# A change to a kernel

A Trainium2 kernel in raw Bass. Each change is traced through the code before it is run; then its result is given, and at the end why.

## The inputs

From the reference program:

~~~python
D_MODEL = 1024
BATCH = 1
SEQ = 128
DEPTH = 2
DEC_BATCH = 1
DEC_SEQ = 512
PAST_LEN = 256
GRID_W = 64
N_EVEN = (DEPTH + 1) // 2
N_ODD = DEPTH // 2
N_MOD = 9
D_FF = 2816
EPS = 1e-6
ROPE_BASE = 10000.0
NEG = -1e30
MLA_HEADS = 8
MLA_NOPE = 64
MLA_ROPE = 32
MLA_QK = MLA_NOPE + MLA_ROPE
MLA_V = 64
MLA_Q_LORA = 256
MLA_KV_LORA = 128
M_HEADS = 4
M_DK = 64
M_DV = 128
M_CHUNK = 128
S_HEADS = 16
S_KV_HEADS = 4
S_GROUP = S_HEADS // S_KV_HEADS
S_HEAD_DIM = 64
S_WINDOW = 128
S_BLOCK = 128
DENSE_Q_BLOCK = 128
DENSE_SWEEP_KEYS = 2048
EVEN_SPLITS = (MLA_Q_LORA, MLA_KV_LORA, MLA_ROPE, M_HEADS * M_DK, M_HEADS * M_DK, M_HEADS * M_DV, M_HEADS * M_DV, 4 * M_HEADS)
EVEN_SPLIT_IDX = tuple(int(v) for v in np.cumsum(EVEN_SPLITS)[:-1])
EVEN_IN = sum(EVEN_SPLITS)
EVEN_MIX = MLA_HEADS * MLA_V + M_HEADS * M_DV
ODD_IN = (S_HEADS + 2 * S_KV_HEADS) * S_HEAD_DIM
ODD_MIX = S_HEADS * S_HEAD_DIM
kernel_name = 'hybrid_mla_mlstm_swa_flow_step'
~~~

The reference program's inputs, by name, type and shape:

~~~text
x_prompt: float32 [1, 128, 1024]
x_sample: float32 [1, 512, 1024]
cache_mla_ckv: float32 [1, 1, 256, 128]
cache_mla_krope: float32 [1, 1, 256, 32]
state_mlstm_C: float32 [1, 1, 2, 4, 64, 128]
state_mlstm_n: float32 [1, 1, 2, 4, 64]
state_mlstm_m: float32 [1, 1, 2, 4]
cache_swa_k: float32 [1, 1, 4, 256, 64]
cache_swa_v: float32 [1, 1, 4, 256, 64]
c: float32 [1, 1024]
c_ctx: float32 [1024]
ada_w: float32 [2, 1024, 9216]
ada_b: float32 [2, 9216]
norm_g: float32 [2, 6, 1024]
ffn_w_gate: float32 [2, 2, 1024, 2816]
ffn_w_up: float32 [2, 2, 1024, 2816]
ffn_w_down: float32 [2, 2, 2816, 1024]
even_w_in: float32 [1, 1024, 1968]
mla_g_qa: float32 [1, 256]
mla_g_kva: float32 [1, 128]
mla_w_qb: float32 [1, 256, 768]
mla_w_kvb: float32 [1, 128, 1024]
mlstm_gate_b: float32 [1, 16]
mlstm_g_out: float32 [1, 512]
even_w_out: float32 [1, 1024, 1024]
odd_w_in: float32 [1, 1024, 1536]
swa_sink: float32 [1, 16]
odd_w_out: float32 [1, 1024, 1024]
~~~

## The kernel

This version passes the check below. Parts that the changes do not touch are left out, as marked.

~~~python
from contextlib import ExitStack
import concourse.bass as bass
# ... lines 3 to 8 stand in the diff
P = 128
D = 1024
KT = D // P
CTX, LAT = 128, 512
T = CTX + LAT
TH = T // 2
PAST = 256
# ... lines 16 to 20 left out
MLA_HEADS, NOPE, ROPE, MLA_V, Q_LORA = 8, 64, 32, 64, 256
MLA_QK = NOPE + ROPE
M_HEADS, M_DK, M_DV = 4, 64, 128
CHUNKS = T // P
S_HEADS, KV_HEADS, HEAD = 16, 4, 64
KEYS = CTX + PAST + LAT
# ... lines 27 to 30 left out
def plan_stages():
# ... lines 32 to 38 left out
        order += [(f"gu{f}", FT, 8), (f"dn{f}", 8, 11)]
    for i, (name, blocks, tiles) in enumerate(order):
        stages[name] = dict(name=name, blocks=blocks, tiles=tiles, base=first,
# ... lines 42 to 56 stand in the diff
    with ExitStack() as ctx:
        def sb(name, shape, dt=F32):
            return ctx.enter_context(nc.sbuf_tensor(name, shape, dt))
        def sem(name):
            return ctx.enter_context(nc.semaphore(name))
        xT = sb("xT", [P, KT, T])
        w_raw = sb("w_raw", [P, 2, SLOT])
        w_hi = sb("w_hi", [P, 2, SLOT], F32R)
        w_lo = sb("w_lo", [P, 2, SLOT], F32R)
        ones = sb("ones", [P, P])
# ... lines 67 to 73 stand in the diff
        m_in = sb("m_in", [P, 8])
# ... lines 75 to 80 stand in the diff
                return scope.enter_context(nc.sbuf_tensor(name, shape, dt))
            cond = asb("cond", [P, KT, 2])
# ... lines 83 to 88 left out
        with ExitStack() as scope:
            def fsb(name, shape, dt=F32):
                return scope.enter_context(nc.sbuf_tensor(name, shape, dt))
            hx_hi = fsb("hx_hi", [P, KT, T], F32R)
            hx_lo = fsb("hx_lo", [P, KT, T], F32R)
# ... lines 94 to 102 left out
        with ExitStack() as scope:
            def esb(name, shape, dt=F32, s=scope):
                return s.enter_context(nc.sbuf_tensor(name, shape, dt))
# ... lines 106 to 112 left out
            with ExitStack() as even:
                pm = esb("pm", [P, 13, T], s=even)
# ... lines 115 to 129 stand in the diff
                    onehot = esb("onehot", [P, 8, P], s=ml)
                    rows3 = esb("rows3", [P, 3, T], s=ml)
                    acol = esb("acol", [P, CHUNKS, ROWS], s=ml)
# ... lines 133 to 141 left out
                    with ExitStack() as early:
                        rows = esb("rows", [P, 6, T], s=early)
                    hm = esb("hm", [P, M_HEADS, T], s=ml)
# ... lines 145 to 164 stand in the diff
        hi_done, lo_done, w_used = sem("hi_done"), sem("lo_done"), sem("w_used")
        act_chain, dve_chain, y_scaled = sem("act_chain"), sem("dve_chain"), sem("y_scaled")
        cond_act, cond_ready = sem("cond_act"), sem("cond_ready")
        row_ready, col_ready, mod_added, mods_ready = sem("row_ready"), sem("col_ready"), sem("mod_added"), sem("mods_ready")
        silu_done, mul_done, hhi_done, block_free = sem("silu_done"), sem("mul_done"), sem("hhi_done"), sem("block_free")
        sq_ready, ssq_done = sem("sq_ready"), sem("ssq_done")
        msq_ready, rstd_ready = sem("msq_ready"), sem("rstd_ready")
        x_ready, xsq_ready, xsq_used = sem("x_ready"), sem("xsq_ready"), sem("xsq_used")
        pre_ready, hxhi_ready, hx_ready = sem("pre_ready"), sem("hxhi_ready"), sem("hx_ready")
        out_stored = sem("out_stored")
        proj_done = sem("proj_done")
# ... lines 176 to 183 stand in the diff
        weigh_ready, gain_ready, state_ready = sem("weigh_ready"), sem("gain_ready"), sem("state_ready")
        numden_ready, head_done = sem("numden_ready"), sem("head_done")
        hm_sq, hm_sum, hm_rstd, hm_f, hm_hi, mix_ready = (sem("hm_sq"), sem("hm_sum"), sem("hm_rstd"), sem("hm_f"),
                                                         sem("hm_hi"), sem("mix_ready"))
        odd_swap, odd_rope = sem("odd_swap"), sem("odd_rope")
# ... lines 189 to 195 stand in the diff
            eng.wait_ge(chain, chained[chain.name])
        ada_w, ffn_gu, ffn_dn = io["ada_w"], io["ffn_gu"], io["ffn_dn"]
        def bank_pair(i):
            return ps[:, 2 * i:2 * i + 2, 0:TH]
        def halves(tile):
            return tile.rearrange("p (n t) -> p n t", n=2)
        def split_hi(act, c, slot, tiles, wait_used=True):
# ... lines 203 to 206 left out
        def split_lo(dve, c, slot, tiles, wait_used=True):
# ... lines 208 to 216 left out
        for layer in range(2):
# ... lines 218 to 233 left out
        def evacuated(i):
            a = sum(kind in BY_ACT for kind, _ in BUILD[:i])
            return a, i - a
# ... lines 237 to 416 stand in the diff
                    nc.tensor.matmul(ps[:, 4 + t % 4, :], swap_o[:], po[:, t, CTX:T], start=True,
                                     stop=True).then_inc(odd_swap, 1)
                for c in range(CHUNKS):
                    if c >= 4:
                        pe.wait_ge(odd_rope, 10 + c - 3)
# ... lines 422 to 426 left out
                pe.wait_ge(o_done, len(MLA_GROUPS) + len(SWA_GROUPS))
                return
            pe.wait_ge(lora_sq, 3)
            for j, (bank, first, last) in enumerate(((0, True, False), (0, False, True), (2, True, True))):
                for h in range(2):
# ... lines 432 to 439 stand in the diff
                if i >= 4:
                    a, d = evacuated(i - 3)
# ... lines 442 to 490 left out
            for i in range(2 * M_HEADS):
# ... lines 492 to 511 left out
                for c in range(CHUNKS):
                    cols = slice(c * P, (c + 1) * P)
# ... lines 514 to 528 left out
        def act_mixer(act, s):
            if s["layer"] == 1:
# ... lines 531 to 537 stand in the diff
            for j in range(3):
                nc.scalar.activation(y[:, j, :], pa[:, j, :], ACT.Square).then_inc(lora_sq, 1)
            act.wait_ge(lora_sum, 1)
            link(act, act_chain, nc.scalar.activation(halves(y[:, 3, :]), bank_pair(0), ACT.Ln, bias=eps_col[:, 0:1],
                                                      scale=1.0 / Q_LORA))
            link(act, act_chain, nc.scalar.activation(halves(y[:, 4, :]), bank_pair(1), ACT.Ln, bias=eps_col[:, 0:1],
                                                      scale=1.0 / P))
            nc.scalar.activation(y[:, 3:5, :], y[:, 3:5, :], ACT.Exp, scale=-0.5).then_inc(lora_rstd, 1)
            for i, (kind, h) in enumerate(BUILD):
# ... lines 547 to 549 left out
                pair = i % 4
                if kind in ("gi", "gf"):
                    j = int(kind == "gf")
                    ins = nc.scalar.copy(halves(tmp[0:ROWS, j, :]), ps[0:ROWS, 2 * pair:2 * pair + 2, 0:TH])
# ... lines 554 to 560 stand in the diff
            act.wait_ge(o_done, len(MLA_GROUPS))
            act.wait_ge(gate_rows, 1)
            link(act, act_chain, nc.scalar.activation(rows[0:ROWS, 5, :], rows[0:ROWS, 4, :], ACT.Abs))
            link(act, act_chain, nc.scalar.activation(rows[0:ROWS, 5, :], rows[0:ROWS, 5, :], ACT.Exp, scale=-1.0))
            nc.scalar.activation(rows[0:ROWS, 5, :], rows[0:ROWS, 5, :], ACT.Ln, bias=one_col[0:ROWS, 0:1]).then_inc(gate_act, 1)
            for c in range(CHUNKS):
                act.wait_ge(turn_ready, c + 1)
                pair = 2 * (c % 4)
# ... lines 569 to 583 left out
            for h in range(M_HEADS):
                act.wait_ge(hm_sum, h + 1)
                out = (decay, weigh, g_inter, floor_m)[h][:]
                link(act, act_chain, nc.scalar.activation(halves(out), bank_pair(h), ACT.Ln, bias=eps_col[:, 0:1],
                                                          scale=1.0 / M_DV))
                nc.scalar.activation(out, out, ACT.Exp, scale=-0.5).then_inc(hm_rstd, 1)
            for h in range(M_HEADS):
                act.wait_ge(hm_f, h + 1)
                nc.scalar.copy(hx_hi[:, 4 + h, :], hm[:, h, :]).then_inc(hm_hi, 1)
# ... lines 593 to 607 stand in the diff
                                               in1=y[:, 3, :], op0=ALU.mult, op1=ALU.mult).then_inc(lora_ready, 1)
            nc.vector.scalar_tensor_tensor(out=ckv_keys[:, 0:CTX], in0=pa[:, 2, 0:CTX], scalar=gains[:, 2:3],
# ... lines 610 to 616 stand in the diff
                link(dve, dve_chain, nc.vector.tensor_tensor(x, x, rope_e[rr, 0, :], ALU.mult))
                return nc.vector.tensor_tensor(x, x, y[rr, scratch, 0:LAT], ALU.add)
            for i, (kind, h) in enumerate(BUILD):
# ... lines 620 to 622 left out
                pair = i % 4
# ... lines 624 to 628 left out
                elif kind == "k":
                    ins = nc.vector.tensor_copy(kh[0:NOPE, h, :].rearrange("p (n t) -> p n t", n=2),
                                                ps[0:NOPE, 2 * pair:2 * pair + 2, 0:KEYS // 2])
# ... lines 632 to 637 stand in the diff
            B, A, M, G, F, SCR = range(6)
            nc.vector.tensor_scalar(rows[R, F, :], tmp[R, 1, :], row_bias[R, 1:2], None, ALU.add).then_inc(gate_rows, 1)
            link(dve, dve_chain, nc.vector.tensor_scalar(rows[R, A, :], tmp[R, 0, :], row_bias[R, 0:1], None, ALU.add))
# ... lines 641 to 649 left out
            def seen(row, d, c):
                if d == 0:
                    return rows[0:M_HEADS, row, c * P:(c + 1) * P], rows[0:M_HEADS, row, (c + 1) * P - 1:(c + 1) * P]
                part = rows[32:32 + M_HEADS, row, c * P:(c + 1) * P]
# ... lines 654 to 733 left out
            for h in range(M_HEADS):
# ... lines 735 to 738 left out
                nc.vector.tensor_tensor(hm[:, h, :], hm[:, h, :], pm[:, PM_O + h, :], ALU.mult).then_inc(hm_f, 1)
            for h in range(M_HEADS):
                dve.wait_ge(hm_hi, h + 1)
                nc.vector.tensor_tensor(hx_lo[:, 4 + h, :], hm[:, h, :], hx_hi[:, 4 + h, :].bitcast(F32),
                                        ALU.subtract).then_inc(mix_ready, 1)
        def sp_mixer_loads(sp, s):
# ... lines 745 to 762 stand in the diff
                sp.wait_ge(o_done, len(MLA_GROUPS))
                sp.dma_start(onehot[0:ROWS], io["onehot"]).then_inc(mix_loaded3, 16)
                sp.dma_start(state0[:], io["state0"]).then_inc(mix_loaded3, 16)
                sp.wait_ge(head_done, 8)
                sp.dma_start(io["out_state"], state_out[:]).then_inc(out_stored, 16)
                sp.dma_start(io["out_m"], m_in[0:ROWS, 6:7]).then_inc(out_stored, 16)
# ... lines 769 to 772 left out
        def _(sp):
# ... lines 774 to 815 left out
            for k in range(KT):
                sp.wait_ge(x_ready, KT * (len(SUBS) - 1) + k + 1)
                sp.dma_start(io["y"][:, k, :], xT[:, k, :]).then_inc(out_stored, 16)
            sp.wait_ge(out_stored, 16 * (KT + N_OUT))
# ... lines 820 to 825 stand in the diff
            nc.scalar.copy(cond_hl[:, :, 0:2], cond_silu[:]).then_inc(cond_act, 1)
            for q in range(2):
# ... lines 828 to 930 left out
        @block.vector
        def _(dve):
# ... lines 933 to 938 stand in the diff
                                    ALU.subtract).then_inc(cond_ready, 1)
            for q in range(2):
                split_lo(dve, q, q, 8, wait_used=False)
            def ada_group(g, par, last_tiles):
# ... lines 943 to 947 left out
                cols = ps[:, 2 + par, 0:8].rearrange("p (j c) -> p j c", c=2)
                nc.vector.tensor_tensor(mods[:, bass.ds(4 * g, 4), :], cols, ada_bias[:, bass.ds(4 * g, 4), :],
                                        ALU.add).then_inc(mod_added, 1)
            dve.wait_ge(in_loaded, CONSTS)
            with dve.Fori(0, 17) as i:
                for par in range(2):
                    ada_group(2 * i + par, par, 8)
# ... lines 955 to 961 stand in the diff
                        j = (layer * NMOD + 3 * sub + 1) * KT
                        last = nc.vector.scalar_tensor_tensor(out=mods[:, j:j + KT, ci], in0=mods[:, j:j + KT, ci],
# ... lines 964 to 966 left out
                        last = nc.vector.scalar_tensor_tensor(out=mods[:, j:j + KT, ci], in0=mods[:, j:j + KT, ci],
# ... lines 968 to 973 left out
            for si, s in enumerate(SUBS):
                n = si
                dve.wait_ge(rstd_ready, 2 * n + 1)
                def scaled(k):
                    if k >= 2:
                        dve.wait_ge(hx_ready, KT * n + k - 1)
                    for ci, (a, b) in enumerate(GROUPS):
                        last = nc.vector.scalar_tensor_tensor(out=tmp[:, k % 2, a:b], in0=xT[:, k, a:b],
# ... lines 982 to 1153 left out
                    pe.wait_ge(proj_done, 16 * s["layer"] + 2 * s["tiles_in"])
# ... lines 1155 to 1170 left out
def lay_out(inp):
# ... lines 1172 to 1260 left out
    w = f["odd_w_in"][0]
    wq = w[:, 0:D].reshape(D, S_HEADS, HEAD)[:, order].reshape(D, D)
# ... lines 1263 to 1269 stand in the diff
OUTS = {"y": (P, KT, T), "out_ckv": (P, CTX), "out_krope": (ROPE, CTX), "out_state": (P, 2, 2, 2 * P),
        "out_m": (ROWS, 1), "out_kv": (P, 4, CTX)}
# ... lines 1272 to 1280 left out
def kernel(**inputs):
# ... lines 1282 to 1285 left out
    io = {k[3:]: nc.dram_tensor(k, v.shape, mybir.dt.from_np(v.dtype), kind="ExternalInput").ap()
          for k, v in arrays.items()}
    for name, shape in OUTS.items():
        io[name] = nc.dram_tensor("res_" + name, shape, F32, kind="ExternalOutput").ap()
# ... lines 1290 to 1292 left out
~~~

## The check

Each version is built for the chip and then run in the instruction-level simulator with its race detector on. The run must end, and the outputs must be finite and agree with the reference within bounds. A version can fail by a data race, a semaphore race, a deadlock, NaN or inf, wrong values, a read of memory that it has not written, or a refusal by the build. The simulator fills memory that was never written with NaN and refuses most reads of bytes that still belong to an earlier tile.

## Change 1, to the kernel above

~~~diff
--- before.py
+++ after.py
@@ -3,6 +3,7 @@
 from concourse import mybir
 F32 = mybir.dt.float32
 F32R = mybir.dt.float32r
+BF16 = mybir.dt.bfloat16
 ACT = mybir.ActivationFunctionType
 ALU = mybir.AluOpType
 AX = mybir.AxisListType
@@ -42,15 +43,25 @@
                             next_tiles=order[i + 1][2] if i + 1 < len(order) else 0)
         first += 2 * blocks
     return stages
-def attention_plan():
-    mla, swa = [], []
-    for h in range(MLA_HEADS):
-        mla.append([("mla", h, -1, 0)])
-        mla.append([("mla", h, n, n) for n in range(LAT // P)])
-    for g in range(KV_HEADS):
-        for n in range(-1, LAT // P):
-            swa.append([("swa", g, n, i) for i in range(S_HEADS // KV_HEADS)])
-    return mla, swa
+def attention_plan(layer):
+    steps, g, u, b = [], 0, 0, 0
+    for lay in range(2):
+        out = []
+        for h in range((MLA_HEADS, KV_HEADS)[lay]):
+            for ns in (((-1, 0),), ((-1, 0), (1,), (2,), (3,)))[lay]:
+                step = []
+                for n in ns:
+                    if lay == 0:
+                        size, local, past = (1, (0, 1), 0) if n < 0 else (LAT // P, (0, (KEYS - CTX) // P), 0)
+                    else:
+                        size, past = S_HEADS // KV_HEADS, 0 if n < 0 else PAST // P
+                        local = (0, 1) if n < 0 else (max(n - 1, 0), min(n + 2, LAT // P))
+                    keys = local[1] - local[0] + past
+                    step.append(dict(g=g, u=u, b=b, h=h, n=n, size=size, local=local, keys=keys, r=64 * (h % 2)))
+                    g, u, b = g + 1, u + size, b + keys
+                out.append(step)
+        steps.append(out)
+    return steps[layer]
 def build(nc, io, upto=99):
     S = plan_stages()
     N_CHUNKS = max(s["base"] + 2 * s["blocks"] for s in S.values())
@@ -67,7 +78,8 @@
         eps_col = sb("eps_col", [P, 1])
         mods = sb("mods", [P, 2 * NMOD * KT, 2])
         rstd = sb("rstd", [P, T])
-        small = sb("small", [P, 64])
+        maxes = sb("maxes", [P, 4, 4])
+        sink_e = sb("sink_e", [P, 4, 4])
         neg_sink = sb("neg_sink", [P, 2 * S_HEADS])
         gains = sb("gains", [P, 8])
         row_bias = sb("row_bias", [P, 3])
@@ -75,6 +87,11 @@
         one_col = sb("one_col", [P, 1])
         ident = sb("ident", [P, P])
         causal = sb("causal", [P, 2, P])
+        ones_r = sb("ones_r", [P, P], F32R)
+        ident_b = sb("ident_b", [P, P], BF16)
+        causal_b = sb("causal_b", [P, 2, 4, P], BF16)
+        sink_half = sb("sink_half", [P, 3, 64])
+        neg_m = sb("neg_m", [P, 4, 4], F32R)
         ps = ctx.enter_context(nc.psum_tensor("ps", [P, 8, 512], F32))
         with ExitStack() as scope:
             def asb(name, shape, dt=F32):
@@ -115,15 +132,12 @@
                 with ExitStack() as mla:
                     qh = esb("qh", [P, MLA_HEADS, T], s=mla)
                     kh = esb("kh", [P, MLA_HEADS, KEYS], s=mla)
-                    vtok = esb("vtok", [P, KEYS // P, MLA_HEADS * MLA_V], s=mla)
+                    vtok = esb("vtok", [P, KEYS // P, MLA_HEADS // 2, 3, MLA_V], s=mla)
                     with ExitStack() as part:
                         pa = esb("pa", [P, 3, T], s=part)
                         w_qb = esb("w_qb", [P, 2, MLA_HEADS * MLA_QK], s=part)
-                        w_kvb = esb("w_kvb", [P, 2, MLA_HEADS * 64], s=part)
-                        ckv_keys = esb("ckv_keys", [P, KEYS], s=part)
                     with ExitStack() as part:
-                        prob_e = esb("prob_e", [P, 2, 768], s=part)
-                        probT_e = esb("probT_e", [P, 6, 512], s=part)
+                        prob_e = esb("prob_e", [P, 3, 512], s=part)
                 with ExitStack() as ml:
                     vaug = esb("vaug", [P, CHUNKS, M_HEADS, 2 * P], s=ml)
                     ktok = esb("ktok", [P, CHUNKS, M_HEADS * M_DK], s=ml)
@@ -145,20 +159,30 @@
                     hs = esb("hs", [P, T], s=ml)
             with ExitStack() as odd:
                 po = esb("po", [P, 12, T], s=odd)
-                v_new = esb("v_new", [P, CHUNKS, KV_HEADS * HEAD], s=odd)
-                v_old = esb("v_old", [P, PAST // P, KV_HEADS * HEAD], s=odd)
+                v_new = esb("v_new", [P, CHUNKS, KV_HEADS // 2, 3, HEAD], s=odd)
+                v_old = esb("v_old", [P, PAST // P, KV_HEADS // 2, 3, HEAD], s=odd)
                 k_old = esb("k_old", [P, 2, PAST], s=odd)
                 rope_o = esb("rope_o", [P, 2, LAT], s=odd)
                 swap_o = esb("swap_o", [P, P], s=odd)
                 turned = esb("turned", [P, 2, LAT], s=odd)
-                prob_o = esb("prob_o", [P, 2, 768], s=odd)
-                probT_o = esb("probT_o", [P, 6, 512], s=odd)
+                prob_o = esb("prob_o", [P, 3, 512], s=odd)
+                diag_o = odd.enter_context(nc.sbuf_tensor("diag_o", [P, 4, 4, P], F32R))
+                sink_diag = esb("sink_diag", [P, 4, 4, P], s=odd)
+                out_o = esb("out_o", [P, 2, 2, 512], s=odd)
         with ExitStack() as scope:
             for name, shape in (("y_", [P, KT, T]), ("sq_", [P, 2, T]), ("ssq_", [P, T])):
                 scope.enter_context(nc.sbuf_tensor(name, shape, F32))
             rope_e = scope.enter_context(nc.sbuf_tensor("rope_e", [P, 2, LAT], F32))
             swap_e = scope.enter_context(nc.sbuf_tensor("swap_e", [P, ROPE], F32))
             pick_rows = scope.enter_context(nc.sbuf_tensor("pick_rows", [P, 2, ROWS], F32))
+            w_kvb = scope.enter_context(nc.sbuf_tensor("w_kvb", [P, 2, MLA_HEADS * 64], F32))
+            ckv_keys = scope.enter_context(nc.sbuf_tensor("ckv_keys", [P, KEYS], F32))
+        with ExitStack() as scope:
+            scope.enter_context(nc.sbuf_tensor("hx_hi_mla", [P, KT // 2, T], F32))
+            with ExitStack() as part:
+                out_e = part.enter_context(nc.sbuf_tensor("out_e", [P, 2, 2, 512], F32))
+            scope.enter_context(nc.sbuf_tensor("hx_rest", [P, KT, T], F32))
+            diag_e = scope.enter_context(nc.sbuf_tensor("diag_e", [P, 4, 4, P], F32R))
         in_loaded = sem("in_loaded")
         const_ready = sem("const_ready")
         raw_ready = [sem("raw_ready0"), sem("raw_ready1")]
@@ -176,8 +200,10 @@
         mix_loaded, mix_loaded2, mix_loaded3 = sem("mix_loaded"), sem("mix_loaded2"), sem("mix_loaded3")
         lora_sq, lora_sum, lora_rstd, lora_ready = sem("lora_sq"), sem("lora_sum"), sem("lora_rstd"), sem("lora_ready")
         built, built_act, built_dve = sem("built"), sem("built_act"), sem("built_dve")
-        s_ready, negm_ready, p_ready, pn_ready = sem("s_ready"), sem("negm_ready"), sem("p_ready"), sem("pn_ready")
-        pt_psum, pt_ready, o_ready, ohi_done, o_done = sem("pt_psum"), sem("pt_ready"), sem("o_ready"), sem("ohi_done"), sem("o_done")
+        s_ready, max_done, diag_ready, st_ready = sem("s_ready"), sem("max_done"), sem("diag_ready"), sem("st_ready")
+        sink_arg, sink_exp, sink_ready, attn_const = sem("sink_arg"), sem("sink_exp"), sem("sink_ready"), sem("attn_const")
+        p_ready, pv_done, o_ready, o_scaled = sem("p_ready"), sem("pv_done"), sem("o_ready"), sem("o_scaled")
+        ohi_done, o_done = sem("ohi_done"), sem("o_done")
         gate_act, gate_rows, rows_ready = sem("gate_act"), sem("gate_rows"), sem("rows_ready")
         turn_ready, turn_act, turn_dve = sem("turn_ready"), sem("turn_act"), sem("turn_dve")
         kq_ready, decay_arg, decay_ready = sem("kq_ready"), sem("decay_arg"), sem("decay_ready")
@@ -189,7 +215,8 @@
         chained = {}
         CONSTS = 9 * 16
         N_OUT = 4 * (upto > 1) + (upto > 4)
-        MLA_GROUPS, SWA_GROUPS = attention_plan()
+        MLA_GROUPS, SWA_GROUPS = [sum(attention_plan(layer), []) for layer in range(2)]
+        KB = KEYS // P
         def link(eng, chain, ins):
             chained[chain.name] = chained.get(chain.name, 0) + 1
             ins.then_inc(chain, 1)
@@ -237,180 +264,222 @@
         QPOS = {h: BUILD.index(("q", h)) for h in range(MLA_HEADS)}
         def pair_flat(i):
             return ps[:, 2 * i:2 * i + 2, :].rearrange("p b c -> p (b c)")
-        def unit_shape(unit):
-            mixer, h, n, i = unit
-            if n < 0:
-                return 512 - P, 512, 1, (0, 1)
-            if mixer == "mla":
-                return 128, 896, 6, (0, 6)
-            lo, hi = max(n - 1, 0), min(n + 2, LAT // P)
-            return 512 - P * (hi - lo), 512 + PAST, hi - lo + 2, (lo, hi)
-        def units_of(groups):
-            return [(u, g, unit, unit[3] == len(group) - 1 or len(group) == 1)
-                    for g, group in enumerate(groups) for u, unit in [(0, x) for x in group]]
-        def numbered(layer):
-            u = sum(len(g) for g in MLA_GROUPS) * layer
-            g0 = len(MLA_GROUPS) * layer
-            out = []
-            for g, group in enumerate((MLA_GROUPS, SWA_GROUPS)[layer]):
-                for j, unit in enumerate(group):
-                    out.append((u, g0 + g, unit, len(group), j == len(group) - 1))
-                    u += 1
-            return out
         def seq_dir(i):
             return i // 2, i % 2
         def pe_attention(pe, layer):
-            units = numbered(layer)
-            probT = (probT_e, probT_o)[layer]
-            prob = (prob_e, prob_o)[layer]
-            n_units = len(units)
-            def scores(u, g, unit, size, last):
-                mixer, h, n, i = unit
-                a, b, blocks, (lo, hi) = unit_shape(unit)
+            steps = attention_plan(layer)
+            prob, diag = (prob_e, prob_o)[layer], (diag_e, diag_o)[layer]
+            def key_block(g, j):
+                if layer == 0:
+                    c = 0 if g["n"] < 0 else CTX + j * P
+                    return kh[0:MLA_QK, g["h"], c:c + P]
+                rs, p, local = slice(g["r"], g["r"] + 64), g["h"] // 2, g["local"][1] - g["local"][0]
+                if g["n"] < 0:
+                    return po[rs, 8 + p, 0:CTX]
+                if j < local:
+                    c = CTX + (g["local"][0] + j) * P
+                    return po[rs, 8 + p, c:c + P]
+                return k_old[rs, p, (j - local) * P:(j - local + 1) * P]
+            def unit_scores(g, i):
+                u = g["u"] + i
                 if u >= 2:
-                    pe.wait_ge(p_ready, u - 1)
+                    pe.wait_ge(max_done, u - 1)
                 bank = 2 * (u % 2)
-                if mixer == "mla":
-                    q0 = 0 if n < 0 else CTX + n * P
-                    query = qh[0:MLA_QK, h, q0:q0 + P]
-                    parts = [kh[0:MLA_QK, h, 0:CTX]] if n < 0 else [kh[0:MLA_QK, h, CTX:CTX + 384],
-                                                                    kh[0:MLA_QK, h, CTX + 384:KEYS]]
+                q0 = 0 if g["n"] < 0 else CTX + g["n"] * P
+                a, b = score_columns(layer, g)
+                if layer == 0:
+                    q0 += i * P
+                    query = qh[0:MLA_QK, g["h"], q0:q0 + P]
+                    k0 = 0 if g["n"] < 0 else CTX
+                    parts = [kh[0:MLA_QK, g["h"], k0:k0 + 512 - a], kh[0:MLA_QK, g["h"], CTX + 512 - a:CTX + b - a]]
                 else:
-                    p, r = h // 2, 64 * (h % 2)
-                    q0 = 0 if n < 0 else CTX + n * P
-                    query = po[r:r + 64, 4 * p + i, q0:q0 + P]
-                    parts = ([po[r:r + 64, 8 + p, 0:CTX]] if n < 0 else
-                             [po[r:r + 64, 8 + p, CTX + lo * P:CTX + hi * P], k_old[r:r + 64, p, :]])
-                w0 = 512 - a
-                ins = nc.tensor.matmul(ps[:, bank, a:512], query, parts[0], start=True, stop=True)
-                if len(parts) > 1:
+                    rs, p, (lo, hi) = slice(g["r"], g["r"] + 64), g["h"] // 2, g["local"]
+                    query = po[rs, 4 * p + i, q0:q0 + P]
+                    k0 = 0 if g["n"] < 0 else CTX + lo * P
+                    parts = [po[rs, 8 + p, k0:k0 + 512 - a], k_old[rs, p, :]]
+                masks = []
+                if layer == 1 and g["n"] >= 0:
+                    if lo < g["n"]:
+                        masks.append((a, 0))
+                    if hi > g["n"] + 1:
+                        masks.append((512 - P, 1))
+                ins = nc.tensor.matmul(ps[:, bank, a:512], query, parts[0], start=True, stop=not masks)
+                for c, side in masks:
+                    ins = nc.tensor.matmul(ps[:, bank, c:c + P], ident_b[:], causal_b[:, side, 0, :], start=False,
+                                           stop=(c, side) == masks[-1])
+                if b > 512:
                     ins = nc.tensor.matmul(ps[:, bank + 1, 0:b - 512], query, parts[1], start=True, stop=True)
                 ins.then_inc(s_ready, 1)
-            def turn(u, g, unit, size, last):
-                blocks = unit_shape(unit)[2]
-                pe.wait_ge(pn_ready, u + 1)
-                if u >= 1:
-                    pe.wait_ge(pt_ready, u)
-                flat = pair_flat(2)
-                for j in range(blocks):
-                    ins = nc.tensor.transpose(flat[:, j * P:(j + 1) * P], prob[:, u % 2, j * P:(j + 1) * P], ident[:])
-                ins.then_inc(pt_psum, 1)
-            def values(u, g, unit, size, last):
-                mixer, h, n, i = unit
-                _, _, blocks, (lo, hi) = unit_shape(unit)
-                pe.wait_ge(pt_ready, u + 1)
-                if g >= 2:
-                    pe.wait_ge(o_done, g - 1)
-                r = 64 * (h % 2)
-                for j in range(blocks):
-                    if mixer == "mla":
-                        v = vtok[:, 0 if n < 0 else 1 + j, h * MLA_V:(h + 1) * MLA_V]
-                    elif n < 0:
-                        v = v_new[:, 0, h * HEAD:(h + 1) * HEAD]
-                    elif j < hi - lo:
-                        v = v_new[:, 1 + lo + j, h * HEAD:(h + 1) * HEAD]
-                    else:
-                        v = v_old[:, j - (hi - lo), h * HEAD:(h + 1) * HEAD]
-                    ins = nc.tensor.matmul(ps[r:r + 64, 6 + g % 2, 0:size * P], v, probT[:, j, 0:size * P],
-                                           start=(j == 0), stop=(j == blocks - 1))
-                ins.then_inc(o_ready, 1)
-            for t in range(n_units + 2):
-                if t < n_units:
-                    scores(*units[t])
-                if 1 <= t <= n_units:
-                    turn(*units[t - 1])
-                if t >= 2 and units[t - 2][4]:
-                    values(*units[t - 2])
+            def block_scores(g, j):
+                b, width = g["b"] + j, g["size"] * P
+                if j == 0:
+                    pe.wait_ge(diag_ready, g["g"] + 1)
+                if b >= 2:
+                    pe.wait_ge(p_ready, b - 1)
+                out = ps[:, 4 + b % 2, 0:width]
+                nc.tensor.matmul(out, ones_r[:], diag[:, g["g"] % 4, 0:g["size"], :].rearrange("p i q -> p (i q)"),
+                                 start=True, stop=False)
+                if layer == 0:
+                    q0 = 0 if g["n"] < 0 else CTX
+                    ins = nc.tensor.matmul(out, key_block(g, j), qh[0:MLA_QK, g["h"], q0:q0 + width], start=False,
+                                           stop=True)
+                else:
+                    rs, p, n, c = slice(g["r"], g["r"] + 64), g["h"] // 2, g["n"], g["local"][0] + j
+                    q0 = 0 if n < 0 else CTX + n * P
+                    side = {n - 1: 1, n + 1: 0}.get(c) if n >= 0 and c < g["local"][1] else None
+                    ins = nc.tensor.matmul(out.rearrange("p (i q) -> p i q", q=P), key_block(g, j),
+                                           po[rs, 4 * p:4 * p + 4, q0:q0 + P], start=False, stop=side is None)
+                    if side is not None:
+                        ins = nc.tensor.matmul(out, ident_b[:], causal_b[:, side].rearrange("p i q -> p (i q)"),
+                                               start=False, stop=True)
+                ins.then_inc(st_ready, 1)
+            def block_values(g, j):
+                h, n, width, b = g["h"], g["n"], g["size"] * P, g["b"] + j
+                pe.wait_ge(p_ready, b + 1)
+                if j == 0 and g["g"] >= 2:
+                    pe.wait_ge(o_scaled, g["g"] - 1)
+                if layer == 0:
+                    v = vtok[:, 0 if n < 0 else 1 + j, h // 2]
+                elif n < 0:
+                    v = v_new[:, 0, h // 2]
+                elif j < g["local"][1] - g["local"][0]:
+                    v = v_new[:, 1 + g["local"][0] + j, h // 2]
+                else:
+                    v = v_old[:, j - (g["local"][1] - g["local"][0]), h // 2]
+                out, last = ps[:, 6 + g["g"] % 2, 0:width], j == g["keys"] - 1
+                cols = slice(64 * (h % 2), 64 * (h % 2) + P)
+                ins = nc.tensor.matmul(out, v.rearrange("p a d -> p (a d)")[:, cols], prob[:, b % 3, 0:width],
+                                       start=(j == 0), stop=last and layer == 0)
+                ins.then_inc(pv_done, 1)
+                if last and layer == 1:
+                    pe.wait_ge(sink_ready, g["g"] - len(MLA_GROUPS) + 1)
+                    ins = nc.tensor.matmul(out, sink_half[:].rearrange("p a d -> p (a d)")[:, cols],
+                                           sink_diag[:, g["g"] % 4].rearrange("p i q -> p (i q)"), start=False, stop=True)
+                    ins.then_inc(o_ready, 1)
+            pe.wait_ge(attn_const, 6)
+            for unit in units_of(steps[0]):
+                unit_scores(*unit)
+            blocks = []
+            for t, step in enumerate(steps):
+                own = [(g, j) for g in step for j in range(g["keys"])]
+                ahead = units_of(steps[t + 1]) if t + 1 < len(steps) else []
+                per = -(-len(ahead) // max(len(own) - 2, 1))
+                for i, (g, j) in enumerate(own):
+                    blocks.append((g, j, ahead[i * per:(i + 1) * per]))
+            for i, (g, j, ahead) in enumerate(blocks):
+                block_scores(g, j)
+                for unit in ahead:
+                    unit_scores(*unit)
+                if i:
+                    block_values(*blocks[i - 1][0:2])
+            block_values(*blocks[-1][0:2])
+        def units_of(step):
+            return [(g, i) for g in step for i in range(g["size"])]
+        def score_columns(layer, g):
+            if g["n"] < 0:
+                return 512 - P, 512
+            if layer == 0:
+                return 128, 896
+            return 512 - P * (g["local"][1] - g["local"][0]), 512 + PAST
         def act_attention(act, layer):
-            units = numbered(layer)
+            steps = attention_plan(layer)
             scale = (MLA_QK ** -0.5, HEAD ** -0.5)[layer]
-            prob, probT = (prob_e, prob_o)[layer], (probT_e, probT_o)[layer]
-            n_units = len(units)
-            for t in range(n_units + 3):
-                if t < n_units:
-                    u, g, unit, size, last = units[t]
-                    a, b, blocks, _ = unit_shape(unit)
-                    act.wait_ge(negm_ready, u + 1)
-                    if u >= 2:
-                        act.wait_ge(pt_psum, u - 1)
-                    c = u % 2
-                    ins = nc.scalar.activation(prob[:, c, 0:b - a], pair_flat(c)[:, a:b], ACT.Exp,
-                                               bias=small[:, c:c + 1], scale=scale, accum_out=small[:, 2 + c:3 + c])
-                    if layer == 1:
-                        head = 4 * unit[1] + unit[3]
-                        ins = nc.scalar.activation(small[:, 6 + c:7 + c], small[:, c:c + 1], ACT.Exp,
-                                                   bias=neg_sink[:, head:head + 1])
-                    ins.then_inc(p_ready, 1)
-                if 1 <= t <= n_units:
-                    u, g, unit, size, last = units[t - 1]
-                    blocks, i = unit_shape(unit)[2], (unit[3] if size > 1 else 0)
-                    act.wait_ge(pt_psum, u + 1)
-                    if i == 0 and g >= 1:
-                        act.wait_ge(o_ready, g)
-                    nc.scalar.copy(probT[:, 0:blocks, i * P:(i + 1) * P],
-                                   pair_flat(2)[:, 0:blocks * P].rearrange("p (j q) -> p j q", q=P)).then_inc(pt_ready, 1)
-                if t >= 3 and units[t - 3][4]:
-                    u, g, unit, size, last = units[t - 3]
-                    act.wait_ge(o_ready, g + 1)
-                    dst, src = mixed(hx_hi, unit, g, size)
-                    nc.scalar.copy(dst, src).then_inc(ohi_done, 1)
-        def mixed(buf, unit, g, size):
-            mixer, h, n, i = unit
-            r = 64 * (h % 2)
-            src = ps[r:r + 64, 6 + g % 2, 0:size * P]
-            if mixer == "mla":
+            prob, outs = (prob_e, prob_o)[layer], (out_e, out_o)[layer]
+            def round_output(g):
+                act.wait_ge(o_scaled, g["g"] + 1)
+                dst, src = mixed(hx_hi, g, outs)
+                nc.scalar.copy(dst, src).then_inc(ohi_done, 1)
+            waiting = []
+            for step in steps:
+                if layer == 1:
+                    for g in step:
+                        act.wait_ge(sink_arg, g["g"] - len(MLA_GROUPS) + 1)
+                        nc.scalar.activation(sink_e[:, g["g"] % 4, :], sink_e[:, g["g"] % 4, :],
+                                             ACT.Exp).then_inc(sink_exp, 1)
+                for i, (g, j) in enumerate((g, j) for g in step for j in range(g["keys"])):
+                    b, width = g["b"] + j, g["size"] * P
+                    act.wait_ge(st_ready, b + 1)
+                    if b >= 3:
+                        act.wait_ge(pv_done, b - 2)
+                    nc.scalar.activation(prob[:, b % 3, 0:width], ps[:, 4 + b % 2, 0:width], ACT.Exp,
+                                         scale=scale).then_inc(p_ready, 1)
+                    if i >= 3 and waiting:
+                        round_output(waiting.pop(0))
+                for g in waiting:
+                    round_output(g)
+                waiting = list(step)
+            for g in waiting:
+                round_output(g)
+        def mixed(buf, g, outs):
+            h, n, r = g["h"], g["n"], g["r"]
+            src = outs[r:r + 64, g["g"] % 2, 1, 0:g["size"] * P]
+            if g["g"] < len(MLA_GROUPS):
                 return (buf[r:r + 64, h // 2, 0:CTX] if n < 0 else buf[r:r + 64, h // 2, CTX:T]), src
             c0 = 0 if n < 0 else CTX + n * P
             return buf[r:r + 64, 4 * (h // 2):4 * (h // 2) + 4, c0:c0 + P], src.rearrange("p (i q) -> p i q", q=P)
         def dve_attention(dve, layer):
-            units = numbered(layer)
+            steps = attention_plan(layer)
             scale = (MLA_QK ** -0.5, HEAD ** -0.5)[layer]
-            prob = (prob_e, prob_o)[layer]
-            n_units = len(units)
-            for t in range(n_units + 3):
-                if t < n_units:
-                    u, g, unit, size, last = units[t]
-                    a, b, blocks, (lo, hi) = unit_shape(unit)
-                    c = u % 2
-                    flat = pair_flat(c)
-                    dve.wait_ge(s_ready, u + 1)
-                    if layer == 1 and unit[2] >= 0:
-                        n = unit[2]
-                        ins = None
-                        if lo < n:
-                            ins = nc.vector.tensor_tensor(flat[:, a:a + P], flat[:, a:a + P], causal[:, 0, :], ALU.add)
-                        if hi > n + 1:
-                            e = 512 - P
-                            ins = nc.vector.tensor_tensor(flat[:, e:e + P], flat[:, e:e + P], causal[:, 1, :], ALU.add)
-                        link(dve, dve_chain, ins)
-                    link(dve, dve_chain, nc.vector.tensor_reduce(small[:, 8 + c:9 + c], flat[:, a:b], AX.X, ALU.max))
+            diag, outs = (diag_e, diag_o)[layer], (out_e, out_o)[layer]
+            def diagonal(out, column, slot, size=4):
+                shape = (P, size, P)
+                return nc.vector.tensor_tensor(out[:, slot, 0:size], ident[:].unsqueeze(1).broadcast_to(shape),
+                                               column[:, slot, 0:size].unsqueeze(2).broadcast_to(shape), ALU.mult)
+            def maxima(step):
+                for g in step:
+                    a, b = score_columns(layer, g)
+                    slot, size = g["g"] % 4, g["size"]
+                    for i in range(size):
+                        u = g["u"] + i
+                        dve.wait_ge(s_ready, u + 1)
+                        nc.vector.tensor_reduce(maxes[:, slot, i:i + 1], pair_flat(u % 2)[:, a:b], AX.X,
+                                                ALU.max).then_inc(max_done, 1)
+                    dve.wait_ge(max_done, g["u"] + size)
                     if layer == 0:
-                        ins = nc.vector.tensor_scalar(small[:, c:c + 1], small[:, 8 + c:9 + c], -scale, None, ALU.mult)
+                        ins = nc.vector.tensor_scalar(neg_m[:, slot, 0:size], maxes[:, slot, 0:size], -1.0, None, ALU.mult)
                     else:
-                        head = S_HEADS + 4 * unit[1] + unit[3]
-                        ins = nc.vector.tensor_scalar(small[:, c:c + 1], small[:, 8 + c:9 + c], -scale,
-                                                      neg_sink[:, head:head + 1], ALU.mult, ALU.min)
-                    ins.then_inc(negm_ready, 1)
-                if 1 <= t <= n_units:
-                    u, g, unit, size, last = units[t - 1]
-                    a, b, blocks, _ = unit_shape(unit)
-                    c = u % 2
-                    dve.wait_ge(p_ready, u + 1)
+                        heads = slice(S_HEADS + 4 * g["h"], S_HEADS + 4 * g["h"] + 4)
+                        ins = nc.vector.scalar_tensor_tensor(out=neg_m[:, slot, :], in0=maxes[:, slot, :], scalar=-1.0,
+                                                             in1=neg_sink[:, heads], op0=ALU.mult, op1=ALU.min)
+                    link(dve, dve_chain, ins)
                     if layer == 1:
-                        link(dve, dve_chain, nc.vector.tensor_tensor(small[:, 2 + c:3 + c], small[:, 2 + c:3 + c],
-                                                                     small[:, 6 + c:7 + c], ALU.add))
-                    link(dve, dve_chain, nc.vector.reciprocal(small[:, 4 + c:5 + c], small[:, 2 + c:3 + c]))
-                    nc.vector.tensor_scalar(prob[:, c, 0:b - a], prob[:, c, 0:b - a], small[:, 4 + c:5 + c], None,
-                                            ALU.mult).then_inc(pn_ready, 1)
-                if t >= 3 and units[t - 3][4]:
-                    u, g, unit, size, last = units[t - 3]
-                    dve.wait_ge(ohi_done, g + 1)
-                    dst, src = mixed(hx_lo, unit, g, size)
-                    hi_part, _ = mixed(hx_hi, unit, g, size)
-                    nc.vector.tensor_tensor(dst, src, hi_part.bitcast(F32), ALU.subtract).then_inc(o_done, 1)
+                        heads = slice(4 * g["h"], 4 * g["h"] + 4)
+                        nc.vector.scalar_tensor_tensor(out=sink_e[:, slot, :], in0=neg_m[:, slot, :].bitcast(F32),
+                                                       scalar=scale, in1=neg_sink[:, heads], op0=ALU.mult,
+                                                       op1=ALU.add).then_inc(sink_arg, 1)
+                    diagonal(diag, neg_m, slot, size).then_inc(diag_ready, 1)
+            def low_output(g):
+                dve.wait_ge(ohi_done, g["g"] + 1)
+                dst, src = mixed(hx_lo, g, outs)
+                nc.vector.tensor_tensor(dst, src, mixed(hx_hi, g, outs)[0].bitcast(F32),
+                                        ALU.subtract).then_inc(o_done, 1)
+            maxima(steps[0])
+            waiting = []
+            for t, step in enumerate(steps):
+                if layer == 1:
+                    for g in step:
+                        dve.wait_ge(sink_exp, g["g"] - len(MLA_GROUPS) + 1)
+                        diagonal(sink_diag, sink_e, g["g"] % 4).then_inc(sink_ready, 1)
+                if t + 1 < len(steps):
+                    maxima(steps[t + 1])
+                for g in waiting:
+                    low_output(g)
+                for g in step:
+                    r, width, par = g["r"], g["size"] * P, g["g"] % 2
+                    if layer == 0:
+                        dve.wait_ge(pv_done, g["b"] + g["keys"])
+                    else:
+                        dve.wait_ge(o_ready, g["g"] - len(MLA_GROUPS) + 1)
+                    link(dve, dve_chain, nc.vector.reciprocal(outs[r:r + 64, par, 0, 0:width],
+                                                              ps[64 - r:P - r, 6 + par, 0:width]))
+                    nc.vector.tensor_tensor(outs[r:r + 64, par, 1, 0:width], ps[r:r + 64, 6 + par, 0:width],
+                                            outs[r:r + 64, par, 0, 0:width], ALU.mult).then_inc(o_scaled, 1)
+                waiting = step
+            for g in waiting:
+                low_output(g)
         def pe_mixer(pe, s):
             if s["layer"] == 1:
-                pe.wait_ge(mix_loaded, 16 * (11 + 4))
+                pe.wait_ge(mix_loaded, 16 * (9 + 5))
                 for t in range(10):
                     if t >= 4:
                         pe.wait_ge(odd_rope, t - 3)
@@ -432,8 +501,8 @@
                     ins = nc.tensor.matmul(ps[:, bank + h, 0:TH], ones[:], y[:, j, h * TH:(h + 1) * TH],
                                            start=first, stop=last)
             ins.then_inc(lora_sum, 1)
-            pe.wait_ge(mix_loaded, 16 * 11)
-            pe.wait_ge(mix_loaded2, 16 * 3)
+            pe.wait_ge(mix_loaded, 16 * 9)
+            pe.wait_ge(mix_loaded2, 16 * 5)
             pe.wait_ge(lora_ready, 3)
             for i, (kind, h) in enumerate(BUILD):
                 pair = i % 4
@@ -531,7 +600,8 @@
                 for c in range(CHUNKS):
                     act.wait_ge(odd_swap, 10 + c + 1)
                     act.wait_ge(odd_rope, 10 + c)
-                    nc.scalar.copy(v_new[:, c, :], ps[:, c % 4, 0:2 * P]).then_inc(odd_rope, 1)
+                    nc.scalar.copy(v_new[:, c, :, 0:3:2, :],
+                                   ps[:, c % 4, 0:2 * P].rearrange("p (a e d) -> p a e d", e=2, d=HEAD)).then_inc(odd_rope, 1)
                 act_attention(act, 1)
                 return
             act.wait_ge(proj_done, 16)
@@ -554,7 +624,8 @@
                 elif kind == "q":
                     ins = nc.scalar.copy(halves(qh[0:MLA_QK, h, :]), ps[0:MLA_QK, 2 * pair:2 * pair + 2, 0:TH])
                 else:
-                    ins = nc.scalar.copy(vtok[:, h, :], ps[:, 2 * pair, :])
+                    ins = nc.scalar.copy(vtok[:, h, :, 0:3:2, :],
+                                         ps[:, 2 * pair, :].rearrange("p (a e d) -> p a e d", e=2, d=MLA_V))
                 ins.then_inc(built_act, 1)
             act.wait_ge(out_stored, 32)
             act_attention(act, 0)
@@ -593,15 +664,18 @@
         def dve_mixer(dve, s):
             if s["layer"] == 1:
                 dve.wait_ge(proj_done, 16 + 12)
-                dve.wait_ge(mix_loaded, 16 * (11 + 4))
+                dve.wait_ge(mix_loaded, 16 * (9 + 5))
                 for t in range(10):
                     dve.wait_ge(odd_swap, t + 1)
                     nc.vector.tensor_tensor(turned[:, t % 2, :], ps[:, 4 + t % 4, :], rope_o[:, 1, :], ALU.mult)
                     link(dve, dve_chain, nc.vector.tensor_tensor(po[:, t, CTX:T], po[:, t, CTX:T], rope_o[:, 0, :], ALU.mult))
                     nc.vector.tensor_tensor(po[:, t, CTX:T], po[:, t, CTX:T], turned[:, t % 2, :],
                                             ALU.add).then_inc(odd_rope, 1)
+                nc.vector.memset(v_new[:, :, :, 1, :], 1.0)
+                nc.vector.memset(v_old[:, :, :, 1, :], 1.0)
                 dve_attention(dve, 1)
                 return
+            nc.vector.memset(vtok[:, :, :, 1, :], 1.0)
             dve.wait_ge(lora_rstd, 1)
             for j in range(2):
                 nc.vector.scalar_tensor_tensor(out=pa[:, j, :], in0=pa[:, j, :], scalar=gains[:, j:j + 1],
@@ -610,7 +684,7 @@
                                            in1=y[:, 4, 0:CTX], op0=ALU.mult, op1=ALU.mult)
             nc.vector.scalar_tensor_tensor(out=ckv_keys[:, CTX + PAST:KEYS], in0=pa[:, 2, CTX:T], scalar=gains[:, 2:3],
                                            in1=y[:, 4, CTX:T], op0=ALU.mult, op1=ALU.mult).then_inc(lora_ready, 1)
-            dve.wait_ge(mix_loaded2, 48)
+            dve.wait_ge(mix_loaded2, 16 * 5)
             rr = slice(NOPE, MLA_QK)
             def rotate(x, swapped, scratch):
                 nc.vector.tensor_tensor(y[rr, scratch, 0:LAT], swapped, rope_e[rr, 1, :], ALU.mult)
@@ -632,6 +706,7 @@
                 else:
                     ins = rotate(qh[rr, h, CTX:T], ps[rr, 2 * pair, :], 1 + h % 2)
                 ins.then_inc(built_dve, 1)
+            dve.wait_ge(out_stored, 32)
             dve_attention(dve, 0)
             dve.wait_ge(o_done, len(MLA_GROUPS))
             R = slice(0, ROWS)
@@ -745,18 +820,19 @@
             sp.wait_ge(w_used, s["chunk"])
             if s["layer"] == 0:
                 sp.dma_start(w_qb[:], io["w_qb"]).then_inc(mix_loaded, 16)
-                sp.dma_start(w_kvb[:], io["w_kvb"]).then_inc(mix_loaded, 16)
-                sp.dma_start(ckv_keys[:, CTX:CTX + PAST], io["ckv_old"]).then_inc(mix_loaded, 16)
                 for h in range(MLA_HEADS):
                     sp.dma_start(kh[NOPE:MLA_QK, h, CTX:CTX + PAST], io["krope_old"]).then_inc(mix_loaded, 16)
             else:
-                for dst, name in ((v_old, "v_old"), (k_old, "k_old"), (rope_o, "rope_o"), (swap_o, "swap_o")):
+                for e in range(2):
+                    sp.dma_start(v_old[:, :, :, 2 * e, :], io["v_old"][:, e]).then_inc(mix_loaded, 16)
+                for dst, name in ((k_old, "k_old"), (rope_o, "rope_o"), (swap_o, "swap_o")):
                     sp.dma_start(dst[:], io[name]).then_inc(mix_loaded, 16)
         def sp_mixer_loads2(sp, s):
             sp.wait_ge(w_used, s["chunk"] + 2 * s["tiles_in"])
             if s["layer"] == 0:
-                for dst, name in ((rope_e, "rope_e"), (swap_e, "swap_e"), (pick_rows, "pick_rows")):
+                for dst, name in ((rope_e, "rope_e"), (swap_e, "swap_e"), (pick_rows, "pick_rows"), (w_kvb, "w_kvb")):
                     sp.dma_start(dst[:], io[name]).then_inc(mix_loaded2, 16)
+                sp.dma_start(ckv_keys[:, CTX:CTX + PAST], io["ckv_old"]).then_inc(mix_loaded2, 16)
                 sp.wait_ge(lora_ready, 3)
                 sp.dma_start(io["out_ckv"], ckv_keys[:, 0:CTX]).then_inc(out_stored, 16)
                 sp.dma_start(io["out_krope"], pm[NOPE:MLA_QK, PM_GATES, 0:CTX]).then_inc(out_stored, 16)
@@ -820,6 +896,11 @@
         @block.scalar
         def _(act):
             act.wait_ge(in_loaded, CONSTS)
+            act.wait_ge(const_ready, 1)
+            nc.scalar.copy(ones_r[:], ones[:]).then_inc(attn_const, 1)
+            nc.scalar.copy(ident_b[:], ident[:]).then_inc(attn_const, 1)
+            for i in range(4):
+                nc.scalar.copy(causal_b[:, :, i, :], causal[:]).then_inc(attn_const, 1)
             nc.scalar.activation(cond_silu[:], cond[:], ACT.Silu).then_inc(cond_act, 1)
             act.wait_ge(cond_act, 1)
             act.wait_ge(cond_ready, 1)
@@ -933,6 +1014,10 @@
             nc.vector.memset(cond_hl[:].bitcast(F32), 0.0).then_inc(cond_ready, 1)
             nc.vector.memset(ones[:], 1.0).then_inc(const_ready, 1)
             nc.vector.memset(eps_col[:], EPS).then_inc(const_ready, 1)
+            nc.vector.memset(sink_half[:], 0.0).then_inc(dve_chain, 1)
+            chained[dve_chain.name] = 1
+            dve.wait_ge(dve_chain, 1)
+            nc.vector.memset(sink_half[:, 1, :], 1.0)
             nc.vector.memset(one_col[:], 1.0).then_inc(const_ready, 1)
             dve.wait_ge(cond_act, 2)
             nc.vector.tensor_tensor(cond_hl[:, :, 2:4], cond_silu[:], cond_hl[:, :, 0:2].bitcast(F32),
@@ -955,7 +1040,7 @@
             ada_group(34, 0, 8)
             ada_group(35, 1, 8)
             dve.wait_ge(mod_added, 36)
-            nc.vector.tensor_scalar(neg_sink[:, S_HEADS:], neg_sink[:, 0:S_HEADS], -1.0, None, ALU.mult)
+            nc.vector.tensor_scalar(neg_sink[:, S_HEADS:], neg_sink[:, 0:S_HEADS], -HEAD ** 0.5, None, ALU.mult)
             for layer in range(2):
                 for sub in range(3):
                     for ci in range(2):
@@ -1263,7 +1348,8 @@
     out["odd_in"] = tiles(np.concatenate([wq, w[:, D:]], 1))
     out["odd_out"] = tiles(f["odd_w_out"][0].reshape(S_HEADS, HEAD, D)[order].reshape(D, D))
     out["k_old"] = c(f["cache_swa_k"][0, 0].reshape(2, 2, PAST, HEAD).transpose(1, 3, 0, 2)).reshape(P, 2, PAST)
-    out["v_old"] = c(f["cache_swa_v"][0, 0].reshape(KV_HEADS, 2, P, HEAD).transpose(2, 1, 0, 3)).reshape(P, 2, -1)
+    v = f["cache_swa_v"][0, 0].reshape(2, 2, PAST // P, P, HEAD)
+    out["v_old"] = c(v.transpose(3, 1, 2, 0, 4))
     sk = np.broadcast_to(f["swa_sink"][0], (P, S_HEADS))
     out["sinks"] = c(sk)
     return out
~~~

### Trace

1. The diff, in order.
- Imports: BF16 is added.
- `attention_plan(layer)`: groups become dicts (`g`, `u`, `b`, `size`, `local`, `keys`) collected into steps.
- Constants: `small` goes; `maxes`, `sink_e`, `ones_r`, `ident_b`, `causal_b`, `sink_half` and `neg_m` arrive.
- Even and odd buffers: `vtok`, `v_new` and `v_old` get a three-slot layout. `probT_*` goes and `prob_*` has 3 slots. `diag_*`, `out_*` and `sink_diag` are new. `w_kvb` and `ckv_keys` move.
- Semaphores: the attention set is replaced.
- PE, ACT and DVE attention are rewritten. Score units use banks 0-3, transposed scores 4-5, outputs 6-7.
- Mixers: `mix_loaded` counts become 9 and 14, `mix_loaded2` becomes 5. Slot 1 of the value tiles is set to ones.
- Loads, ACT and DVE constant setup, `neg_sink` scale, host layout of `v_old`.

2. The plan by hand. Layer 0: each head is one step with two groups, n=-1 (size 1, 1 key block) and n=0 (size 4, 6 key blocks). That makes 5 units and 7 blocks a head, 16 groups, 40 units and 56 blocks in all. Layer 1, head 0:
- step 0: g16 (u40-43, b56, 1 block) and g17 (u44-47, b57-60)
- step 1: g18 (u48-51, b61-65, 5 blocks)
- step 2: g19 (u52-55, `local=(1,4)`, b66-70, 5 blocks)
- step 3: g20 (u56-59, `local=(2,4)`, b71-74, 4 blocks)
- step 4, head 1: g21 (u60-63) and g22 (u64-67)

3. Space. The even MLA branch was 33280+63488+21504 = 118272 bytes. It is now 33280+20480+28672+21504+13824 = 117760, so it shrinks by 512. Odd goes from 67072 to 82944, still under the even figure above. Top-level constants grow by about 3.5 KiB. The complete total cannot be formed, since lines 106 to 112 are left out.

4. Load counts. Layer 0 issues `w_qb` plus 8 `krope_old` = 9. Layer 1 adds 2 `v_old` and 3 others = 5. `16 * (9 + 5)` matches. `mix_loaded2` has four names plus `ckv_old` = 5, matching `16 * 5`.

5. Values layout. Is the denominator on the right partitions? For even h, `cols` is 0:128, giving V in output rows 0:64 and ones in 64:128. For odd h, `cols` is 64:192, giving ones in 0:64 and V in 64:128. `ps[64 - r:P - r, ...]` reads the ones half both times. The host order (p, e, block, a, d) agrees with `v_old[:, :, :, 2 * e, :]`. Closed.

6. Numerics. `ones_r` times `diag` puts -max of query q in column q on every key row, and Exp applies `scale` to the sum. In layer 1, -8·sink enters through `min`, and `sink_e` is scale·`neg_m` + sink, using the same rounded `neg_m`. `sink_half` adds it to the ones rows only, after `dve.wait_ge(dve_chain, 1)` orders its two memsets. Closed.

7. Aliases. `out_e` sits 10240 bytes into its scope and `diag_e` at 30720. If `hx_hi` starts at that base, these are blocks 4-7 of `hx_hi` and `hx_lo`, while MLA outputs use blocks 0-3. The first `diag_e` write follows `s_ready`, hence the PE build, and `dve.wait_ge(out_stored, 32)` covers the `ckv_keys` store. On the printed lines this closes. In the n=-1 case of layer 0, `parts[1]` is the empty slice 256:256, built but never used in a matmul. Whether the builder objects to it is not settled by the printed lines.

8. Slot reuse. `diag` slot g%4 is rewritten in `maxima(t+1)`. Group g-4 lies in step t-1 or earlier, and DVE has already passed that group's output wait. `prob` slot b%3 is guarded by `pv_done, b - 2`. Closed.

9. Progress in layer 0. There are 7 own blocks and 5 ahead units, so `per = ceil(5/5) = 1`. At the first block of step t, PE issues unit u0, which needs `max_done` u0-1, reached in `maxima(t)`. The final values of step t-1 follow in the same iteration. The unit at i=2 needs u0 reduced; by then PE has issued everything that DVE needs to finish scaling step t-1. `low_output` needs `ohi_done`, which ACT gives at i=3 and i=4 without waiting on this DVE step. For the last step `ahead` is empty. Layer 0 runs through.

10. Progress in layer 1, steps 0 to 2. Each has 5 own blocks with 4 units ahead, so `per = ceil(4/3) = 2`. At the first block of step 1 the units are u52 and u53. u53 needs `max_done` 52, that is units up to 51, reduced in `maxima(steps[1])`, which does not depend on the values not yet issued. Then `block_values` runs for the previous step's last block. Good.

11. Layer 1, step 3. Own blocks are 4, and ahead is the two size-4 groups of head 1, 8 units. `per = -(-8 // max(4 - 2, 1))` = 4. So the first iteration of step 3 carries u60, u61, u62 and u63. Can all four pass before the previous block's values? The body order is `block_scores(g, j)`, `for unit in ahead: unit_scores(*unit)`, then `if i: block_values(*blocks[i - 1][0:2])`. The values for b70, the last block of g19, come after all four units.
- u60 waits for `max_done` 59 and u61 for 60; `maxima(steps[3])` supplies both.
- u62 executes `pe.wait_ge(max_done, u - 1)` = 61, which requires unit 60 to be reduced. Unit 60 belongs to steps[4], so it is reduced by `maxima(steps[t + 1])` at DVE step t=3.

12. Can DVE reach that call? Its step 2 ends with the scaling of g19, preceded by `dve.wait_ge(o_ready, g["g"] - len(MLA_GROUPS) + 1)` = 4. The fourth `o_ready` is incremented only in `block_values` for g19 with `last` true, j=4, b70. PE has not issued it, because it stands at u62's wait. `max_done` stays at 60 and `o_ready` at 3. No other instruction increments either one.

13. Could ACT break the cycle? It touches neither `max_done` nor `o_ready`. After the exponential of b71 it waits for `st_ready` 73, which PE would give only later. The sink term does not help either: DVE's `sink_ready` for g19 is already given at the start of its step 2. The cycle is PE on `max_done` 61 against DVE on `o_ready` 4. It depends on program order alone, so every schedule meets it.

14. Ranking. The certain fault is the circular wait at the first layer 1 step that looks ahead to a new head, brought about by `per` = 4 with the values placed after the ahead units. Less likely are a build refusal over the empty slice or space, and an alias race hidden by left-out lines; either would come earlier if real, but nothing printed shows one. The forecast is that the run stops in layer 1 attention with engines waiting on each other.

Verdict before the run: it deadlocks (chance of passing: 4 in 100).

### Result

The version deadlocked.

~~~text
DeadlockException: Deadlock detected!
simulate(): machine quiescent with 52 timeline(s) still parked — deadlock:
  core 0 I-11546: parked on SemWait { wait: SyncWait { sync_type: semaphore, id: 143, ant_name: Some("max_done"), wait_mode: sem_ge_imm, wait_value: Some(61), wait_reg: None }, receive_overhead_ns: 29 }
  core 0 I-13628: parked on SemWait { wait: SyncWait { sync_type: semaphore, id: 96, ant_name: Some("barrier_Pool_Activation_PE_DVE_SP_gather"), wait_mode: sem_ge_imm, wait_value: Some(4), wait_reg: None }, receive_overhead_ns: 8 }
  core 0 I-13661: parked on SemWait { wait: SyncWait { sync_type: semaphore, id: 105, ant_name: Some("lo_done"), wait_mode: sem_ge_reg, wait_value: None, wait_reg: Some("SP_tmp_384") }, receive_overhead_ns: 0 }
[cut]
~~~

## Trying a fix

Steps 11 and 12 found this fault: the parked `max_done` wait for 61 is u62's on PE, blocking b70's values and the fourth `o_ready`. The printed message is cut before any DVE wait. A repair must issue the previous block's values before look-ahead units, whatever `per` is.

~~~diff
--- before.py
+++ after.py
@@ -369,8 +369,8 @@
             for i, (g, j, ahead) in enumerate(blocks):
                 block_scores(g, j)
+                if i:
+                    block_values(*blocks[i - 1][0:2])
                 for unit in ahead:
                     unit_scores(*unit)
-                if i:
-                    block_values(*blocks[i - 1][0:2])
             block_values(*blocks[-1][0:2])
         def units_of(step):
~~~

With b70's values issued first, DVE scales g19, enters step 3 and reduces u60, so u62 proceeds. The moved values wait on `p_ready`, `o_scaled` of the second group back and `sink_ready`, none of which needs the units now behind them. No count or buffer changes. The remaining risk is a race or wrong value in the rest of layer 1 that the stop hid; a pass is expected. Chance of passing: 86 in 100.

The patched version passed the check.

The pass confirms that the cycle through u62's wait is gone and that the check finds no second fault in the rest of layer 1; the patched version was not run on a chip. The patch cures the cycle and keeps the look-ahead. PE now waits for the previous block's exponentials before issuing further score units. The prologue's units have no pending values behind them, so they need no mending. A repair need not put the values before every look-ahead unit, as was said before the run: with only u60 and u61 in the first block of step 3 and the rest in later blocks, b70's values would also be issued (by the same count, not run).

## Why change 1 failed

Each engine's waits stand in program order, and no other printed instruction raises either semaphore of the cycle. Before the change, PE issued one score unit per turn, waiting for the exponential of the unit two back, and the values due followed in that turn; no look-ahead burst could hold them back. The cyclic wait would hang a chip as well (not run); the Trainium skill's page on debugging hangs lists unsatisfiable semaphore waits as a cause.

The trace in hindsight. The forecast was right, and steps 11 and 12 decided it. Step 3 could not form the space total, and step 7 rested on an unseen base for `hx_hi`. Step 9 is wrong that ACT reaches `i` = 3 without waiting on that DVE step: the scores of that block stand on PE behind the unit at `i` = 2, which needs u0 reduced in `maxima` of that step. That call precedes `low_output`, so the step's conclusion holds. The result settles that the build accepts the empty slice 256:256 and the space, since a program ran. The patched version keeps that slice and the `out_e` and `diag_e` placement, and it passes in the simulator.

To carry over. When look-ahead work stands on an engine before work that another engine awaits, recount the largest burst, here at the step with the fewest blocks and the most units ahead, and check that no look-ahead wait needs a consumer that is itself waiting for values issued later on the same engine.
